# A change to a kernel

A Trainium2 kernel in raw Bass. Each change is traced through the code before it is run; then its result is given, and at the end why.

## The inputs

From the reference program:

~~~python
D_MODEL = 1024
BATCH = 1
SEQ = 256
DEPTH = 2
HEAD_DIM = 64
BRANCH_WIDTH = 256
N_HEADS_A = 4
IDX_HEADS = 4
IDX_DIM = 32
TOPK_MAX = 256
N_GROUPS_B = 4
GROUP_DIM_B = 64
CHUNK = 128
N_HEADS_C = 4
CONV_WIDTH = 3
Q_BLOCK = 128
ROPE_THETA = 10000.0
N_BRANCH = 4
N_EXPERT_GROUPS = 4
EXPERTS_PER_GROUP = 8
N_EXPERTS = N_EXPERT_GROUPS * EXPERTS_PER_GROUP
TOPK_IN_GROUP = 2
D_EXPERT = 256
MOE_BLOCK = 128
EPS = 1e-6
SPLIT_SIZES = (BRANCH_WIDTH, BRANCH_WIDTH, BRANCH_WIDTH,
               IDX_HEADS * IDX_DIM, IDX_DIM, IDX_HEADS,
               BRANCH_WIDTH, BRANCH_WIDTH,
               BRANCH_WIDTH, BRANCH_WIDTH, BRANCH_WIDTH,
               BRANCH_WIDTH, BRANCH_WIDTH, BRANCH_WIDTH,
               N_BRANCH * D_MODEL)
W_IN_COLS = sum(SPLIT_SIZES)
kernel_name = 'hybrid_gated_mixer_hmoe'
_drawn_inputs = setup_inputs
def setup_inputs(seed: int = 0) -> dict:
    key = jax.random.key(seed)
    ks = jax.random.split(key, 19)
    def nrm(k, shape, fan):
        return jax.random.normal(k, shape, jnp.float32) * fan ** -0.5
    def noise(k, shape, s):
        return jax.random.normal(k, shape, jnp.float32) * s
    return {
        'x': jax.random.normal(ks[0], (BATCH, SEQ, D_MODEL), jnp.float32),
        'positions': jnp.broadcast_to(jnp.arange(SEQ, dtype=jnp.int32), (BATCH, SEQ)),
        'norm1_g': 1.0 + noise(ks[1], (DEPTH, D_MODEL), 0.02),
        'w_in': nrm(ks[2], (DEPTH, D_MODEL, W_IN_COLS), D_MODEL),
        'sgu_ln_g': 1.0 + noise(ks[3], (DEPTH, BRANCH_WIDTH), 0.02),
        'sgu_ln_b': noise(ks[4], (DEPTH, BRANCH_WIDTH), 0.02),
        'w_spatial': nrm(ks[5], (DEPTH, N_GROUPS_B, CHUNK, CHUNK), CHUNK),
        'b_spatial': 1.0 + noise(ks[6], (DEPTH, N_GROUPS_B, CHUNK), 0.1),
        'conv_w': nrm(ks[7], (DEPTH, CONV_WIDTH, BRANCH_WIDTH), CONV_WIDTH),
        'w_branch': nrm(ks[8], (DEPTH, N_BRANCH, BRANCH_WIDTH, D_MODEL), BRANCH_WIDTH),
        'w_out': nrm(ks[9], (DEPTH, D_MODEL, D_MODEL), D_MODEL),
        'norm2_g': 1.0 + noise(ks[10], (DEPTH, D_MODEL), 0.02),
        'w_router_group': nrm(ks[11], (DEPTH, D_MODEL, N_EXPERT_GROUPS), D_MODEL),
        'b_router_group': noise(ks[12], (DEPTH, N_EXPERT_GROUPS), 0.01),
        'w_router_expert': nrm(ks[13], (DEPTH, D_MODEL, N_EXPERTS), D_MODEL),
        'b_router_expert': noise(ks[14], (DEPTH, N_EXPERTS), 0.01),
        'w_exp_gate': nrm(ks[15], (DEPTH, N_EXPERTS, D_MODEL, D_EXPERT), D_MODEL),
        'w_exp_up': nrm(ks[16], (DEPTH, N_EXPERTS, D_MODEL, D_EXPERT), D_MODEL),
        'w_exp_down': nrm(ks[17], (DEPTH, N_EXPERTS, D_EXPERT, D_MODEL), D_EXPERT),
        'norm_f_g': 1.0 + noise(ks[18], (D_MODEL,), 0.02),
    }
def setup_inputs(seed=0):
    import zlib
    import numpy as np
    out = dict(_drawn_inputs(seed))
    spreads = {}
    factors = {'sgu_ln_g': 3.628, 'sgu_ln_b': 3.573, 'b_router_group': 4.051, 'norm_f_g': 2.908}
    for name, (base, spread) in spreads.items():
        noise = np.random.default_rng([zlib.crc32(name.encode()), seed]).standard_normal(out[name].shape)
        drawn = base * np.exp(spread * noise) if base else spread * noise
        out[name] = __import__('jax').numpy.asarray(drawn.astype(out[name].dtype))
    for name, factor in factors.items():
        out[name] = (out[name] * factor).astype(out[name].dtype)
    return out
~~~

## The kernel

This version passes the check below. Parts that the changes do not touch are left out, as marked.

~~~python
import math
from contextlib import ExitStack
import numpy as np
import concourse.bass as bass
from concourse import mybir
F32 = mybir.dt.float32
F32R = mybir.dt.float32r
I32 = mybir.dt.int32
ACT = mybir.ActivationFunctionType
ALU = mybir.AluOpType
AX = mybir.AxisListType
D = 1024
T = 256
DEPTH = 2
P = 128
TT = T // P
C = D // P
# ... lines 18 to 22 left out
NE, NG, EG = 32, 4, 8
# ... lines 24 to 51 left out
GE = 4
GROUPS = NE // GE
SLOTS = 32
MAXPASS = T // SLOTS
# ... lines 56 to 70 left out
PG2, PBS, PCW, PBR = 0, C, C + 4, C + 10
NSMALL = PBR + NG + NE
PER_LAYER = dict(
    hi_done=2 * NU, lo_done=2 * NU, half_used=2 * NU, xn_act=1, xn_dve=1, tr_out=3, diag_ok=1, ir_mm=1, xT_mm=13, xT_hi=10, xT_lo=12,
    first=1, ws_T=1, ws_ready=1, block_out=22, rot_i=2, rot_a=2, idx_T=1, idx_out=1, rel_mm=2, rel_out=2,
    qk_T=1, qk_out=1, zc_mm=2, zc_out=2, zabs=4, zln=2, zarg=2, zexp=2, pT_mm=4, pT_out=4, pv_mm=4, y_out=4,
    conv_y=1, ln_var=1, ln_root=1, vn_dve=1, vn_done=1, sgu_mm=1, yb_done=1, yT_mm=3, yT_hi_out=4, yT_lo_out=4,
# ... lines 78 to 84 stand in the diff
          w_out, norm2_g, w_rg, b_rg, w_re, b_re, w_eg, w_eu, w_ed, norm_f_g, out):
    ctx = ExitStack()
    with ctx:
        def sb(name, shape, dt=F32):
            return ctx.enter_context(nc.sbuf_tensor(name, shape, dt))
# ... lines 90 to 98 left out
        hT_hi = over("hT_hi", [P, C, T], LATE + 4 * UNIT)
        hT_lo = over("hT_lo", [P, C, T], LATE + 5 * UNIT)
        yT_hi = over("yT_hi", [P, 2, 2, T], LATE + 6 * UNIT)
        yT_lo = over("yT_lo", [P, 2, 2, T], LATE + 6 * UNIT + HALF)
        hT = late[:, 4 * UNIT:5 * UNIT].rearrange("p (c t) -> p c t", c=C)
        x = sb("x", [P, TT, D])
        wide = sb("wide", [P, TT, D])
# ... lines 106 to 116 left out
        wr = sb("wr", [P, C, NG + NE])
# ... lines 118 to 125 left out
        slot_no = sb("slot_no", [P, SLOTS])
        slot_cur = sb("slot_cur", [P, SLOTS])
        slots_on = sb("slots_on", [P, SLOTS])
# ... lines 129 to 132 left out
        g_rows = sb("g_rows", [2 * DEPTH * C, P])
        gT = sb("gT", [P, 2 * DEPTH * C])
# ... lines 135 to 149 left out
        bdT = wide[:, 0, 0:512].rearrange("p (m t) -> p m t", m=2)
        ikT = wide[:, 0, 512:768]
# ... lines 152 to 154 left out
        merged = wide
        vn = idx
        diag = mb[:, 0:T].rearrange("p (t s) -> p t s", t=TT)
        pick = idx[:, :, 0:P]
        wpick = idx[:, :, P:2 * P]
        hG = [b_.rearrange("p (c s) -> p c s", c=C) for b_ in
# ... lines 161 to 164 left out
        hid = brf[0:SLOTS, 512:1024].rearrange("p (a f) -> p a f", a=2)
# ... lines 166 to 172 left out
        ps = ctx.enter_context(nc.psum_tensor("ps", [P, 8, 512], F32))
        def sem(name):
            return ctx.enter_context(nc.semaphore(name))
        st_loaded = [sem(f"st_loaded{i}") for i in range(MRING)]
        gu_loaded = [sem(f"gu_loaded{i}") for i in range(RP)]
        d_loaded = [sem(f"d_loaded{i}") for i in range(RD)]
        x_loaded1 = sem("x_loaded1")
        x_loaded, pos_loaded, g1_loaded, once_loaded = (sem("x_loaded"), sem("pos_loaded"), sem("g1_loaded"),
                                                        sem("once_loaded"))
        layer_loaded, gain_loaded = sem("layer_loaded"), sem("gain_loaded")
        out_stored, x_out = sem("out_stored"), sem("x_out")
        out_act, out_dve, gained = sem("out_act"), sem("out_dve"), sem("gained")
        tab, dve_c, pool_c = sem("tab"), sem("dve_c"), sem("pool_c")
        squares, root, inv_rms = sem("squares"), sem("root"), sem("inv_rms")
        hi_done, lo_done, half_used, xn_act, xn_dve = (
            sem("hi_done"), sem("lo_done"), sem("half_used"), sem("xn_act"), sem("xn_dve"))
        tr_out, diag_ok, ir_mm, gain_mm, gain_out = (
            sem("tr_out"), sem("diag_ok"), sem("ir_mm"), sem("gain_mm"), sem("gain_out"))
        xT_mm, xT_hi, xT_lo, first, ws_T = (
            sem("xT_mm"), sem("xT_hi"), sem("xT_lo"), sem("first"), sem("ws_T"))
        ws_ready, block_out, rot_i, rot_a, idx_T = (
            sem("ws_ready"), sem("block_out"), sem("rot_i"), sem("rot_a"), sem("idx_T"))
        idx_out, rel_mm, rel_out, qk_T, qk_out = (
            sem("idx_out"), sem("rel_mm"), sem("rel_out"), sem("qk_T"), sem("qk_out"))
        zc_mm, zc_out, zabs, zln, zarg = (
            sem("zc_mm"), sem("zc_out"), sem("zabs"), sem("zln"), sem("zarg"))
        zexp, pT_mm, pT_out, pv_mm, y_out = (
            sem("zexp"), sem("pT_mm"), sem("pT_out"), sem("pv_mm"), sem("y_out"))
        conv_y, ln_var, ln_root, vn_dve, vn_done = (
            sem("conv_y"), sem("ln_var"), sem("ln_root"), sem("vn_dve"), sem("vn_done"))
        sgu_mm, yb_done, yT_mm, yT_hi_out, yT_lo_out = (
            sem("sgu_mm"), sem("yb_done"), sem("yT_mm"), sem("yT_hi_out"), sem("yT_lo_out"))
        la_mm, la_max, la_exp, gate_prod, gate_sum = (
            sem("la_mm"), sem("la_max"), sem("la_exp"), sem("gate_prod"), sem("gate_sum"))
# ... lines 207 to 213 stand in the diff
        scat_T, scatT_out, gu_mm, silu_out = (
            sem("scat_T"), sem("scatT_out"), sem("gu_mm"), sem("silu_out"))
        hid_out, hid_T, hidT_out, down_mm = (
            sem("hid_out"), sem("hid_T"), sem("hidT_out"), sem("down_mm"))
        y_act, y_dve, scat_mm, x_add = sem("y_act"), sem("y_dve"), sem("scat_mm"), sem("x_add")
        x_slot, x_diff, x_pick, x_wpick, x_gath, x_hG = (
            sem("x_slot"), sem("x_diff"), sem("x_pick"), sem("x_wpick"), sem("x_gath"), sem("x_hG"))
        x_wT, x_scatT, x_load, x_gu, x_silu, x_hid = (
            sem("x_wT"), sem("x_scatT"), sem("x_load"), sem("x_gu"), sem("x_silu"), sem("x_hid"))
        x_end = sem("x_end")
        x_hT, x_hidT, x_dn, x_y, x_sc, x_sum = (
            sem("x_hT"), sem("x_hidT"), sem("x_dn"), sem("x_y"), sem("x_sc"), sem("x_sum"))
        def layer_count(layer):
            return lambda s_, v: (s_, PER_LAYER[s_.name] * layer + v)
        w_in_v = w_in.rearrange("l (c p) n -> l p c n", c=C)
        w_br_v = w_branch.rearrange("l b (k p) n -> l b p k n", p=P)
        w_out_v = w_out.rearrange("l (c p) n -> l p c n", p=P)
        w_eg_v = w_eg.rearrange("l e (p c) f -> (l e) p c f", c=C)
        w_eu_v = w_eu.rearrange("l e (p c) f -> (l e) p c f", c=C)
# ... lines 233 to 249 left out
        def load_mixer_unit(sp, u, l):
            kind = MIXER_UNITS[u]
            s = stage(u, l)
            if kind[0] == "in":
                _, c0, n, h = kind
                dst = slot(s).rearrange("p (k n) -> p k n", k=4)[:, :, 0:n]
                src = w_in_v[l][:, 4 * h:4 * h + 4, c0:c0 + n]
            elif kind[0] == "branch":
                dst = slot(s).rearrange("p (k n) -> p k n", k=2)
                src = w_br_v[l][kind[1]]
            else:
                dst = slot(s).rearrange("p (k n) -> p k n", k=2)
                src = w_out_v[l][:, 2 * kind[1]:2 * kind[1] + 2, :]
            sp.dma_start(dst, src).then_inc(st_loaded[s], 16)
# ... lines 264 to 281 left out
        def load_gate_up(sp, e, l):
            w = pair_slot(e, l)
            for part, src in enumerate((w_eg_v, w_eu_v)):
                sp.dma_start(w[:, part * UNIT:(part + 1) * UNIT].rearrange("p (c f) -> p c f", c=C),
# ... lines 286 to 303 left out
        def square_of_x(t):
            nc.scalar.activation(wide[:, t, :], x[:, t, :], ACT.Square, accum_out=ss[:, t:t + 1]).then_inc(squares, 1)
# ... lines 306 to 321 left out
        def g1_col(l, c):
            return gT[:, C * l + c:C * l + c + 1]
        def g2_col(l, c):
            return gT[:, C * (DEPTH + l) + c:C * (DEPTH + l) + c + 1]
        def keep_warm(k, bank_no):
            for _ in range(k):
                nc.tensor.matmul(ps[:, bank_no, 0:P], ones[:], ident[:], start=True, stop=True,
                                 skip_group_check=True)
        xp = [x[:, t, :].rearrange("p (q c) -> p c q", c=C) for t in range(TT)]
        xnp = [wide[:, t, :].rearrange("p (c q) -> p c q", c=C) for t in range(TT)]
        def bank(b, n=1):
            return ps[:, b, :] if n == 1 else ps[:, b:b + n, :]
        with nc.Block() as whole:
            @whole.tensor
            def _(pe):
                pe.wait_ge(pool_c, 2)
                keep_warm(13, 3)
# ... lines 339 to 342 left out
                for l in range(DEPTH):
                    L = layer_count(l)
                    mm = nc.tensor.matmul
# ... lines 346 to 349 left out
                    def three(dst, st, mv, start, stop):
                        mm(dst, st[0], mv[0], start=start, stop=False, skip_group_check=True)
                        mm(dst, st[0], mv[1], start=False, stop=False, skip_group_check=True)
                        return mm(dst, st[1], mv[0], start=False, stop=stop, skip_group_check=True)
# ... lines 354 to 363 left out
                    def in_half(v, use, layout):
# ... lines 365 to 369 left out
                        begin, end = chunks[0][0] == 0, chunks[-1][0] == C - 1
# ... lines 371 to 377 left out
                        elif layout == "transposed":
# ... lines 379 to 390 left out
                        if v < 4:
                            for c, k in chunks:
                                pe.wait_ge(*L(xT_lo, XT_GROUP_OF[c] + 1))
                                for dst, st, mv, opens in outs:
# ... lines 395 to 405 left out
                    def wide_unit(u, use, st, first_, last_):
                        for v in (2 * u, 2 * u + 1):
# ... lines 408 to 412 left out
                            for n, (hf, t) in enumerate(order):
# ... lines 414 to 419 left out
                                elif first_ and last_ and v % 2 == 1 and n == 1:
# ... lines 421 to 430 left out
                    def logits(qk, t, b0, done):
                        w = P * (t + 1)
                        for m in range(2):
                            for r in range(2):
                                ins = mm(ps[:, b0 + r, 256 * m:256 * m + w],
                                         qk[HD * r:HD * r + HD, m, P * t:P * t + P],
                                         qk[HD * r:HD * r + HD, 2 + m, 0:w], start=(m == 0), stop=True,
                                         skip_group_check=True)
# ... lines 439 to 445 left out
                    def pv(v, t, b0):
                        for s_, h in enumerate((0, 2, 1, 3)):
                            for b in range(t + 1):
                                ins = mm(ps[:, b0, HD * h:HD * h + HD], pT[:, b, s_, :],
                                         v[:, b, HD * h:HD * h + HD], start=(b == 0), stop=(b == t),
                                         skip_group_check=True)
# ... lines 452 to 459 left out
                    if l == 0:
                        pe.wait_ge(x_loaded, 16)
                        x_transposes(0, 0, C)
                        pe.wait_ge(g1_loaded, 32)
                        nc.tensor.transpose(ps[:, 2, 0:2 * DEPTH * C], g_rows[:], ident[0:2 * DEPTH * C, 0:2 * DEPTH * C])\
                            .then_inc(gain_mm, 1)
                        pe.wait_ge(x_loaded1, 16)
                        x_transposes(1, 0, C)
                    else:
                        for k in range(4):
                            pe.wait_ge(*layer_count(l - 1)(x_add, 4 * GROUPS - 3 + k))
                            x_transposes(k // 2, C // 2 * (k % 2), C // 2 * (k % 2) + C // 2)
# ... lines 472 to 479 left out
                    for t in range(TT):
                        ins = mm(ps[:, 6, P * t:P * t + P], ones[:], diag[:, t, :], start=(t == 0), stop=True,
                                 skip_group_check=True)
# ... lines 483 to 490 left out
                    for t, b0 in ((0, 4), (1, 6)):
                        w = P * (t + 1)
                        for h in range(IH):
                            dst = ps[:, 4, P * h:P * h + P] if t == 0 else ps[:, 6 + h // 2,
                                                                             T * (h % 2):T * (h % 2) + T]
                            ins = mm(dst, iqT[:, h, P * t:P * t + P], ikT[:, 0:w], start=True, stop=True,
                                     skip_group_check=True)
# ... lines 498 to 526 left out
                    for g in range(NG):
                        ins = mm(ps[:, 6, P * g:P * g + P], wsT[:, g, :], vn[:, :, HD * g:HD * g + HD],
                                 start=(g == 0), stop=True, skip_group_check=True)
# ... lines 530 to 585 left out
                    wide_unit(32, 22, m_tile(0), True, False)
                    pe.wait_ge(*L(gate_sum, 6))
                    m_transposes(4)
                    wide_unit(33, 22, m_tile(1), False, False)
                    pe.wait_ge(*L(xT_lo, 9))
# ... lines 591 to 597 stand in the diff
                            ins = nc.tensor.transpose(ps[:, 4 + 2 * t + c // 4, P * (c % 4):P * (c % 4) + P],
                                                      x[:, t, P * c:P * c + P], ident[:])
                            if c % 4 == 3:
                                ins.then_inc(xT_mm, 1)
                    for t in range(TT):
                        for c in range(C):
                            if c % 4 == 0:
                                pe.wait_ge(*(L(xT_lo, 10), L(xT_lo, 11), L(xT_lo, 12), L(xT_hi, 10))[2 * t + c // 4])
# ... lines 606 to 612 stand in the diff
                    mm(ps[:, 2, 32:96], ones[:], m0.broadcast_to([P, 2, NE]), start=False, stop=False,
                       skip_group_check=True)
# ... lines 615 to 627 stand in the diff
                    def gate_up(w, hg, i, b, done, second_half=None):
                        w = w.rearrange("p (s c f) -> p s c f", s=2, c=C)
                        for c in range(C):
                            if c == C // 2 and second_half is not None:
                                pe.wait_ge(*second_half)
                            for j in range(4):
                                ins = mm(ps[32 * j:32 * j + 32, b, 0:P], hg[:, c, SLOTS * i:SLOTS * i + SLOTS],
                                         w[:, :, c, 64 * j:64 * j + 64], start=(c == 0), stop=(c == C - 1))
                        ins.then_inc(done, 1)
                    def hid_transposes(par, done):
                        for k in range(2):
                            ins = nc.tensor.transpose(ps[:, 4, SLOTS * k:SLOTS * k + SLOTS], hid[:, par, k::2],
                                                      ident[0:SLOTS, 0:SLOTS])
                        ins.then_inc(done, 1)
                    def down(w, par, b, done):
                        w = w.rearrange("p (k d) -> p k d", k=2)
                        for k in range(2):
                            for q in range(4):
                                ins = mm(ps[32 * q:32 * q + 32, b, 0:256], hidT[:, par, k, :],
                                         w[:, k, 256 * q:256 * q + 256], start=(k == 0), stop=(k == 1))
                        ins.then_inc(done, 1)
                    def wpick_transposes(done):
                        for t in range(TT):
                            ins = nc.tensor.transpose(ps[:, 7, P * t:P * t + P], wpick[:, t, :], ident[:])
# ... lines 652 to 669 stand in the diff
                        if e >= 2:
                            pe.wait_ge(*L(y_act, e - 1))
                            pe.wait_ge(*L(y_dve, e - 1))
                        down(down_slot(e, l), e % 2, 5 + e % 2, down_mm)
                    def scatter_group(g, banks, in_turn):
                        pe.wait_ge(*L(scatT_out, g + 1))
                        pe.wait_ge(*L(y_act, GE * g + GE))
                        pe.wait_ge(*L(y_dve, GE * g + GE))
                        if g >= 1:
                            pe.wait_ge(*L(x_add, 4 * g))
                        for k in range(4):
                            t, hf = k // 2, k % 2
                            if k == 1 and g + 2 < GROUPS:
                                pe.wait_ge(*L(gath_out, 2 * (g + 2) + 1))
                            if k >= 2 and in_turn:
                                pe.wait_ge(*L(x_add, 4 * g + k - 1))
                            mm(bank(banks[k]), scatT[:, t, :], y_slots[g % 2][:, 512 * hf:512 * hf + 512],
                               start=True, stop=True).then_inc(scat_mm, 1)
                    def hid_expert(e):
                        pe.wait_ge(*L(hid_out, e + 1))
# ... lines 690 to 697 stand in the diff
                        g, i = e // GE, e % GE
                        if i == 0 and g + 1 < GROUPS:
                            gather_group(g + 1)
                        if i == 1 and g >= 1:
                            scatter_group(g - 1, (7, 0, 7, 0), True)
                        if i == 2:
                            pe.wait_ge(*L(wpick_ok, g + 1))
                            if g >= 1:
                                pe.wait_ge(*L(x_add, 4 * g - 1))
                            wpick_transposes(scat_T)
                        if e + 2 < NE:
                            gate_up_expert(e + 2)
                        if e + 1 < NE:
                            hid_expert(e + 1)
                        if e + 2 >= NE:
                            keep_warm(4, 1)
                        down_expert(e)
                        if e == NE // 2:
                            pe.wait_ge(*L(passes_ok, 1))
                            most = pe.value_load(npass[0:1, 0:1], min_val=1, max_val=MAXPASS)
                    keep_warm(4, 1)
                    scatter_group(GROUPS - 1, (7, 0, 1, 2), False)
# ... lines 720 to 725 left out
                def extra_pass():
                    n = pe.snap(extra)
                    pe.wait_ge(x_pick, n + 1)
                    gather(0, x_gath)
# ... lines 730 to 732 left out
                    for i in range(GE):
                        pe.wait_ge(x_load, 192 * n + 48 * (i + 1))
                        gate_up(x_pair, hG[0], i, 2, x_gu)
                        pe.wait_ge(x_hid, 4 * n + i + 1)
                        for k in range(2):
                            ins = mm(ps[:, 4, SLOTS * k:SLOTS * k + SLOTS], hid[:, 0, k::2],
                                     ident[0:SLOTS, 0:SLOTS], start=True, stop=True)
# ... lines 740 to 746 left out
                    for k in range(4):
                        t, hf = k // 2, k % 2
                        ins = mm(bank((7, 0, 1, 4)[k]), scatT[:, t, :], y_slots[0][:, 512 * hf:512 * hf + 512],
# ... lines 750 to 752 left out
                for l in range(DEPTH):
                    most, fork = passes[l]
                    nc.switch_bb(f"pe_more_{l}", parent=fork)
                    with pe.Fori(1, most):
                        with pe.Fori(0, GROUPS):
                            extra_pass()
                    pe.wait_ge(x_sum, pe.snap(extra))
                    keep_warm(1, 3)
# ... lines 761 to 763 left out
            def _(sp):
# ... lines 765 to 771 left out
                for l in range(DEPTH):
# ... lines 773 to 776 left out
                    for kind, e in FIRST_LOADS[l]:
# ... lines 778 to 780 left out
                        elif name == "yT":
                            sp.wait_ge(*L(half_used, 2 * NU - 4))
                        elif name in ("split", "lo0", "lo1", "hT1"):
                            sp.wait_ge(*L(half_used, 2 * NU))
                        elif name == "hT0":
# ... lines 786 to 807 left out
                    sp.wait_ge(*L(passes_ok, 1))
                    most = sp.value_load(npass[0:1, 0:1], min_val=1, max_val=MAXPASS)
                    def extra_pass(g):
                        n = sp.snap(extra)
                        for i in range(GE):
                            sp.wait_ge(x_dn, 4 * n + i + 1)
                            for part, src in enumerate((w_eg_v, w_eu_v)):
                                sp.dma_start(x_pair[:, part * UNIT:(part + 1) * UNIT]
                                             .rearrange("p (c f) -> p c f", c=C),
                                             src[l * NE + g * GE + i]).then_inc(x_load, 16)
                            sp.dma_start(x_down.rearrange("p (k d) -> p k d", k=2), w_ed_v[l * NE + g * GE + i])\
                                .then_inc(x_load, 16)
                        sp.reg_add(extra, extra, 1)
                    with sp.If(most > 1):
                        sp.wait_ge(*L(gu_mm, NE))
                        sp.wait_ge(*L(down_mm, NE))
                        with sp.Fori(1, most):
                            with sp.Fori(0, GROUPS) as g:
                                extra_pass(g)
                sp.wait_ge(*L(gu_mm, max(e for e in range(NE) if PAIRS[DEPTH - 1][e % RP] == 0) + 1))
                sp.dma_start(gain, norm_f_g.rearrange("(o n) -> o n", o=1).broadcast_to([P, D]))\
                    .then_inc(gain_loaded, 16)
                sp.wait_ge(out_dve, 1)
                sp.dma_start(out[0][P:2 * P, :], wide[:, 1, :]).then_inc(out_stored, 16)
                sp.wait_ge(out_stored, 16 * TT)
            @whole.scalar
            def _(act):
                act.dma_start(pos_i[:], positions[0].rearrange("(t p) -> p t", p=P),
                              allow_slow_non_contiguous=True).then_inc(pos_loaded, 16)
                for k, src in enumerate((norm1_g, norm2_g)):
                    act.dma_start(g_rows[DEPTH * C * k:DEPTH * C * (k + 1), :],
# ... lines 839 to 844 left out
                nc.scalar.activation(gT[:], ps[:, 2, 0:2 * DEPTH * C], ACT.Copy).then_inc(gain_out, 1)
                for l in range(DEPTH):
                    L = layer_count(l)
                    A = nc.scalar.activation
                    small = small_all[:, l, :]
# ... lines 850 to 855 left out
                    def block_evac(k, dst, b0, func=ACT.Copy, n=512):
# ... lines 857 to 860 left out
                        A(dst, ps[:, b0:b0 + 2, 0:n], func).then_inc(block_out, 1)
# ... lines 862 to 865 left out
                    def token_evac(k, dst, b0, func=ACT.Copy, n=512):
                        act.wait_ge(*L(half_used, 2 * LAST_UNIT[k] + 2))
                        for t in range(TT):
                            ins = A(dst[:, t, :], ps[:, b0 + t, 0:n], func, scale=ir[:, t:t + 1])
# ... lines 870 to 934 left out
                    A(qkT_c[:, 0:2, :], bank(0), ACT.Copy).then_inc(block_out, 1)
# ... lines 936 to 951 left out
                    A(cxT[:, 0:2, :], bank(0), ACT.Copy).then_inc(block_out, 1)
# ... lines 953 to 1014 left out
                    def mT_high(k, dst, b0):
                        for b in range(2):
                            act.wait_ge(*L(xT_mm, k + b + 2))
                            A(dst(b), ps[:, b0 + b, :], ACT.Copy).then_inc(xT_hi, 1)
# ... lines 1019 to 1037 left out
                    A(xnp[0], xp[0], ACT.Copy, scale=ir[:, 0:1]).then_inc(xn_act, 1)
# ... lines 1039 to 1045 left out
                    def hidT_of(e):
                        act.wait_ge(*L(hid_T, e + 1))
                        A(hidT[:, e % 2, :, :], ps[:, 4, 0:2 * SLOTS], ACT.Copy).then_inc(hidT_out, 1)
# ... lines 1049 to 1051 left out
                    for e in range(NE):
                        g, i = e // GE, e % GE
                        if i == 2:
                            act.wait_ge(*L(scat_T, g + 1))
                            A(scatT, ps[:, 7, 0:2 * P], ACT.Copy).then_inc(scatT_out, 1)
# ... lines 1057 to 1065 left out
                        if e == NE // 2:
                            act.wait_ge(*L(passes_ok, 1))
                            most = act.value_load(npass[0:1, 0:1], min_val=1, max_val=MAXPASS)
                    def extra_pass():
# ... lines 1070 to 1072 left out
                        for i in range(GE):
# ... lines 1074 to 1076 left out
                            A(hidT[:, 0, :, :], ps[:, 4, 0:2 * SLOTS], ACT.Copy).then_inc(x_hidT, 1)
# ... lines 1078 to 1089 left out
                for t in range(TT):
                    act.wait_ge(*layer_count(DEPTH - 1)(x_add, 4 * (GROUPS - 1) + 2 * t + 2))
# ... lines 1092 to 1095 left out
                nc.scalar.activation(wide[:, 0, :], xg[:, 0, :], ACT.Copy, scale=ir[:, 0:1]).then_inc(out_act, 1)
                act.wait_ge(out_act, 1)
                act.dma_start(out[0][0:P, :], wide[:, 0, :]).then_inc(out_stored, 16)
            @whole.gpsimd
            def _(pool):
# ... lines 1101 to 1131 left out
                def layer_load(layer):
                    for k, src in enumerate((sgu_ln_g, sgu_ln_b)):
                        pool.dma_start(lnp[:, k, :], src[layer].rearrange("(o n) -> o n", o=1)
                                       .broadcast_to([P, BW])).then_inc(layer_loaded, 16)
# ... lines 1136 to 1155 left out
                for l in range(DEPTH):
# ... lines 1157 to 1217 left out
                    nc.gpsimd.tensor_tensor(slot_cur[:], slot_no[:], ones[:, 0:SLOTS], ALU.mult).then_inc(x_slot, 1)
# ... lines 1219 to 1223 left out
                    pool.wait_ge(*L(passes_ok, 1))
                    for g in range(GROUPS):
                        pool.wait_ge(*L(pick_ok, g + 1))
                        if g >= 1:
                            pool.wait_ge(*L(scat_T, g))
# ... lines 1229 to 1231 left out
                        ins.then_inc(wpick_ok, 1)
# ... lines 1233 to 1250 left out
                    with pool.If(most > 1):
                        pool.wait_ge(*L(x_add, 4 * GROUPS))
# ... lines 1253 to 1259 left out
            def _(dve):
# ... lines 1261 to 1298 left out
                for l in range(DEPTH):
                    L = layer_count(l)
                    small = small_all[:, l, :]
# ... lines 1302 to 1343 left out
                    def select_mask(t):
                        dst = score_of[t]
                        link(V.tensor_scalar(dst, dst, TAKEN / 1.5, MASKED, ALU.is_gt, ALU.mult))
                        link(V.tensor_tensor(dst, dst, mask_a[:, P:] if t == 0 else mask_a[:], ALU.add))
                    def stick_logits(t, b0):
# ... lines 1349 to 1353 left out
                        V.scalar_tensor_tensor(zc[:, :, 0:w],
# ... lines 1355 to 1357 left out
                                               .broadcast_to([P, NH, w]), ALU.mult, ALU.add).then_inc(zc_out, 1)
# ... lines 1359 to 1450 left out
                    def gate(j, use):
                        hf = j % 2
                        dve.wait_ge(*L(block_out, use + 1))
                        dst = merged[:, :, 512 * hf:512 * hf + 512] if j < 2 else sig[:]
                        V.tensor_tensor(dst, sig[:], br[:, hf, :, :], ALU.mult).then_inc(gate_prod, 1)
                    def mT_low(k, dst, hi_part, b0):
                        for b in range(2):
                            dve.wait_ge(*L(xT_hi, k + b + 2))
                            V.tensor_tensor(dst(b), ps[:, b0 + b, :].rearrange("p (k t) -> p k t", k=2),
# ... lines 1460 to 1480 left out
                    V.tensor_tensor(wsT[:], bank(4).rearrange("p (g t) -> p g t", g=NG),
                                    incl_T[:].rearrange("p (o t) -> p o t", o=1).broadcast_to([P, NG, P]),
                                    ALU.mult).then_inc(ws_ready, 1)
                    lo(6)
                    scaled_evac(2, qkT_c[:, 2:4, :], bank(1))
# ... lines 1486 to 1489 left out
                    scaled_evac(3, bdT, bank(3))
# ... lines 1491 to 1497 left out
                    scaled_evac(4, cxT[:, 2:4, :], bank(1))
# ... lines 1499 to 1559 left out
                    for t in range(TT):
                        dve.wait_ge(*(L(mid_mm, 1), L(half_used, 2 * NU))[t])
                        for hf in range(2):
                            xs = x[:, t, 512 * hf:512 * hf + 512]
                            ins = V.tensor_tensor(xs, xs, bank(2 * hf + t), ALU.add)
# ... lines 1565 to 1567 left out
                    for k in range(3):
                        t, c0 = k // 2, 4 * (k % 2)
                        g2_part = gT[:, C * (DEPTH + l) + c0:C * (DEPTH + l) + c0 + 4]\
                            .rearrange("p (c o) -> p c o", o=1).broadcast_to([P, 4, P])
                        dve.wait_ge(*L(xT_mm, 9 + k + 1))
                        V.tensor_tensor(hT[:, c0:c0 + 4, P * t:P * t + P],
                                        bank(4 + k).rearrange("p (c s) -> p c s", c=4),
# ... lines 1575 to 1577 left out
                    V.tensor_scalar(xnp[1], xp[1], ir[:, 1:2], None, ALU.mult).then_inc(xn_dve, 1)
                    dve.wait_ge(once_loaded, 16 * SMALL_LOADS)
                    for t in range(TT):
                        dve.wait_ge(*L(route_mm, t + 1))
                        ins = V.scalar_tensor_tensor(rl[:, t, :], ps[:, t, 0:NG + NE], ir[:, t:t + 1],
                                                     small[:, PBR:PBR + NG + NE], ALU.mult, ALU.add)
# ... lines 1584 to 1588 left out
                    def bc(ap, w):
                        return ap.rearrange("p (t o) -> p t o", o=1).broadcast_to([P, TT, w])
# ... lines 1591 to 1599 left out
                    sel = r3(40, NG).rearrange("p t (g o) -> p t g o", o=1).broadcast_to([P, TT, NG, EG])
# ... lines 1601 to 1607 left out
                    V.tensor_tensor(r3(64, EG), ing, ranked[:, :, 0:1].broadcast_to([P, TT, EG]), ALU.subtract)\
# ... lines 1609 to 1615 left out
                    both4 = both.rearrange("p t (o e) -> p t o e", o=1).broadcast_to([P, TT, NG, EG])
                    V.tensor_tensor(m4, sel, both4, ALU.mult).then_inc(member_ok, 1)
                    def pick_group(g):
                        if g >= 1:
                            dve.wait_ge(*L(gath_mm, 2 * g))
                            dve.wait_ge(*L(wpick_ok, g))
                        V.tensor_tensor(pick.rearrange("p t (i s) -> p t i s", i=GE),
                                        rankm[:, :, GE * g:GE * g + GE].rearrange("p t (i o) -> p t i o", o=1)
                                        .broadcast_to([P, TT, GE, SLOTS]),
                                        slot_no[:].rearrange("p (o a s) -> p o a s", o=1, a=1)
                                        .broadcast_to([P, TT, GE, SLOTS]), ALU.is_equal).then_inc(pick_ok, 1)
# ... lines 1627 to 1634 left out
                    link(V.tensor_tensor(part, r3(16, EG), both, ALU.mult))
                    link(V.tensor_reduce(sum_e, part, AX.X, ALU.add))
                    link(V.tensor_tensor(sum_e, sum_e, sum_g, ALU.mult))
                    link(V.reciprocal(sum_e, sum_e))
                    link(V.tensor_tensor(part, part, bc(sum_e, EG), ALU.mult))
                    V.tensor_tensor(wt[:].rearrange("p t (g e) -> p t g e", g=NG), sel,
# ... lines 1641 to 1658 stand in the diff
                                                  ps[32 * j:32 * j + 32, b, 64:128], ALU.mult)
                        return ins
                    def hidden_expert(e):
                        dve.wait_ge(*L(silu_out, e + 1))
                        hidden(e % 2, 2 + e % 2).then_inc(hid_out, 1)
                    def add_group(g, banks):
                        for k in range(4):
                            t, hf = k // 2, k % 2
# ... lines 1667 to 1675 stand in the diff
                        if i == 0 and g + 1 < GROUPS:
                            gather_out(g + 1)
                        if i == 1 and g >= 1:
                            add_group(g - 1, (7, 0, 7, 0))
                        if i == GE - 1 and g + 2 < GROUPS:
                            pick_group(g + 2)
                        if e + 2 < NE:
                            hidden_expert(e + 2)
                        dve.wait_ge(*L(down_mm, e + 1))
                        for q in (2, 3):
                            ins = V.tensor_copy(y_slots[g % 2][SLOTS * i:SLOTS * i + SLOTS, 256 * q:256 * q + 256],
                                                ps[32 * q:32 * q + 32, 5 + e % 2, 0:256])
                        ins.then_inc(y_dve, 1)
                        if e == NE // 2:
                            dve.wait_ge(*L(passes_ok, 1))
                            most = dve.value_load(npass[0:1, 0:1], min_val=1, max_val=MAXPASS)
                    add_group(GROUPS - 1, (7, 0, 1, 2))
                    def extra_pass():
                        n = dve.snap(extra)
                        dve.wait_ge(x_diff, n + 1)
                        V.tensor_scalar(pick, pick, 0.0, None, ALU.is_equal).then_inc(x_pick, 1)
                        dve.wait_ge(x_gath, n + 1)
                        for b in range(2):
                            ins = gather_evac(hG[0], b)
                        ins.then_inc(x_hG, 1)
                        for i in range(GE):
# ... lines 1702 to 1704 left out
                            for q in range(4):
                                ins = V.tensor_copy(y_slots[0][SLOTS * i:SLOTS * i + SLOTS, 256 * q:256 * q + 256],
# ... lines 1707 to 1709 left out
                        for k in range(4):
                            t, hf = k // 2, k % 2
                            xs = x[:, t, 512 * hf:512 * hf + 512]
                            ins = V.tensor_tensor(xs, xs, bank((7, 0, 1, 4)[k]), ALU.add)
                        ins.then_inc(x_sum, 1)
                        dve.reg_add(extra, extra, 1)
                    with dve.If(most > 1):
                        with dve.Fori(1, most):
                            with dve.Fori(0, GROUPS):
# ... lines 1719 to 1723 left out
                for t in range(TT):
                    dve.wait_ge(*layer_count(DEPTH - 1)(x_add, 4 * (GROUPS - 1) + 2 * t + 2))
# ... lines 1726 to 1729 left out
                V.tensor_scalar(wide[:, 1, :], xg[:, 1, :], ir[:, 1:2], None, ALU.mult).then_inc(out_dve, 1)
# ... lines 1731 to 1748 left out
~~~

## The check

Each version is built for the chip and then run in the instruction-level simulator with its race detector on. The run must end, and the outputs must be finite and agree with the reference within bounds. A version can fail by a data race, a semaphore race, a deadlock, NaN or inf, wrong values, a read of memory that it has not written, or a refusal by the build. The simulator fills memory that was never written with NaN and refuses most reads of bytes that still belong to an earlier tile.

## Change 1, to the kernel above

~~~diff
--- before.py
+++ after.py
@@ -78,7 +78,7 @@
     la_mm=2, la_max=2, la_exp=2, gate_prod=8, gate_sum=6, mid_mm=1, wide_mm=4, x_mid=2,
     route_mm=2, gmax=1, gexp=1, emax=1, eexp=1, member_ok=1,
     rank_mm=1, passes_ok=1,
-    pick_ok=GROUPS, wpick_ok=GROUPS, gath_mm=2 * GROUPS, gath_out=2 * GROUPS, scat_T=GROUPS, scatT_out=GROUPS,
+    lead_mm=1, lead_out=1, pick_ok=GROUPS, wpick_ok=GROUPS, gath_mm=2 * GROUPS, gath_out=2 * GROUPS, scat_T=GROUPS, scatT_out=GROUPS,
     gu_mm=NE, silu_out=NE, hid_out=NE, hid_T=NE, hidT_out=NE, down_mm=NE, y_act=NE, y_dve=NE,
     scat_mm=4 * GROUPS, x_add=4 * GROUPS)
 def build(nc, x_in, positions, norm1_g, w_in, sgu_ln_g, sgu_ln_b, w_spatial, b_spatial, conv_w, w_branch,
@@ -207,7 +207,7 @@
         mid_mm, x_mid, route_mm, gmax = sem("mid_mm"), sem("x_mid"), sem("route_mm"), sem("gmax")
         gexp, emax, eexp, member_ok, rank_mm = (
             sem("gexp"), sem("emax"), sem("eexp"), sem("member_ok"), sem("rank_mm"))
-        passes_ok = sem("passes_ok")
+        passes_ok, lead_mm, lead_out = sem("passes_ok"), sem("lead_mm"), sem("lead_out")
         wide_mm = sem("wide_mm")
         pick_ok, wpick_ok, gath_mm, gath_out = (
             sem("pick_ok"), sem("wpick_ok"), sem("gath_mm"), sem("gath_out"))
@@ -591,7 +591,6 @@
                     wide_unit(34, 22, m_tile(2), False, False)
                     wide_unit(35, 22, m_tile(3), False, True)
                     pe.wait_ge(layer_loaded, 16 * 5 * (l + 1))
-                    keep_warm(4, 7)
                     for t in range(TT):
                         pe.wait_ge(*L(x_mid, t + 1))
                         for c in range(C):
@@ -606,7 +605,7 @@
                             ins = mm(ps[:, t, 0:NG + NE], hT[:, c, P * t:P * t + P], wr[:, c, :],
                                      start=(c == 0), stop=(c == C - 1), skip_group_check=True)
                         ins.then_inc(route_mm, 1)
-                    keep_warm(11, 7)
+                    keep_warm(8, 7)
                     pe.wait_ge(*L(member_ok, 1))
                     m0, m1 = member[:, 0:1, :], member[:, 1:2, :]
                     mm(ps[:, 2, 0:64], incl_T[:], member[:], start=True, stop=False, skip_group_check=True)
@@ -615,13 +614,13 @@
                     mm(ps[:, 2, 64:96], ones[:], m1, start=False, stop=True, skip_group_check=True)\
                         .then_inc(rank_mm, 1)
                     keep_warm(5, 7)
-                    def gather(g, dst_done):
+                    def gather(g, dst_done, s0=0):
                         for b in range(2):
                             for c in range(4):
                                 cc = 4 * b + c
                                 for t in range(TT):
-                                    ins = mm(ps[:, b, P * c:P * c + P], wide[:, t, P * cc:P * cc + P],
-                                             pick[:, t, :], start=(t == 0), stop=(t == TT - 1),
+                                    ins = mm(ps[:, b, P * c + s0:P * c + P], wide[:, t, P * cc:P * cc + P],
+                                             pick[:, t, s0:], start=(t == 0), stop=(t == TT - 1),
                                              skip_group_check=True)
                             if dst_done is gath_mm or b == 1:
                                 ins.then_inc(dst_done, 1)
@@ -652,18 +651,27 @@
                         ins.then_inc(done, 1)
                     def gather_group(g):
                         pe.wait_ge(*L(pick_ok, g + 1))
-                        if g == 0:
-                            pe.wait_ge(*L(xn_act, 1))
-                            pe.wait_ge(*L(xn_dve, 1))
                         if g >= 3:
                             pe.wait_ge(*L(x_add, 4 * (g - 2)))
-                        gather(g, gath_mm)
+                        gather(g, gath_mm, SLOTS if g == 0 else 0)
+                    def gather_lead():
+                        pe.wait_ge(*L(pick_ok, 1))
+                        pe.wait_ge(*L(xn_act, 1))
+                        pe.wait_ge(*L(xn_dve, 1))
+                        for c in range(C):
+                            for t in range(TT):
+                                ins = mm(ps[:, 4, SLOTS * c:SLOTS * c + SLOTS], wide[:, t, P * c:P * c + P],
+                                         pick[:, t, 0:SLOTS], start=(t == 0), stop=(t == TT - 1), skip_group_check=True)
+                        ins.then_inc(lead_mm, 1)
                     def gate_up_expert(e):
                         pe.wait_ge(*gu_loads(e, l))
-                        if e % GE == 0:
+                        first_of = 1 if e < GE else 0
+                        if e == 0:
+                            pe.wait_ge(*L(lead_out, 1))
+                        elif e % GE == first_of:
                             pe.wait_ge(*L(gath_out, 2 * (e // GE) + 1))
                         gate_up(pair_slot(e, l), hG[e // GE % 2], e % GE, 2 + e % 2, gu_mm,
-                                L(gath_out, 2 * (e // GE) + 2) if e % GE == 0 else None)
+                                L(gath_out, 2 * (e // GE) + 2) if e and e % GE == first_of else None)
                     def down_expert(e):
                         pe.wait_ge(*d_loads(e, l))
                         pe.wait_ge(*L(hidT_out, e + 1))
@@ -690,8 +698,9 @@
                         if e >= 1:
                             pe.wait_ge(*L(hidT_out, e))
                         hid_transposes(e % 2, hid_T)
+                    gather_lead()
+                    gate_up_expert(0)
                     gather_group(0)
-                    gate_up_expert(0)
                     gate_up_expert(1)
                     hid_expert(0)
                     for e in range(NE):
@@ -1641,18 +1650,23 @@
                                     part.rearrange("p t (o e) -> p t o e", o=1)
                                     .broadcast_to([P, TT, NG, EG]), ALU.mult)
                     link(V.tensor_reduce(cnts, ps[:, 2, 64:96], AX.X, ALU.max))
+                    dve.wait_ge(*L(lead_mm, 1))
+                    V.tensor_tensor(hG[0][:, :, 0:SLOTS], ps[:, 4, 0:C * SLOTS].rearrange("p (c s) -> p c s", c=C),
+                                    small[:, PG2:PG2 + C].rearrange("p (c o) -> p c o", o=1).broadcast_to([P, C, SLOTS]),
+                                    ALU.mult).then_inc(lead_out, 1)
                     beyond = prod32.rearrange("p t g e -> p (t g e)")[:, 0:MAXPASS]
                     link(V.tensor_tensor(beyond, cnts.broadcast_to([P, MAXPASS]), limits[:], ALU.is_gt))
                     link(V.tensor_reduce(cnts, beyond, AX.X, ALU.add))
                     V.tensor_copy(npass[:], cnts[0:1, :]).then_inc(passes_ok, 1)
-                    def gather_evac(dst, b):
-                        return V.tensor_tensor(dst[:, 4 * b:4 * b + 4, :], bank(b).rearrange("p (c s) -> p c s", c=4),
+                    def gather_evac(dst, b, s0=0):
+                        return V.tensor_tensor(dst[:, 4 * b:4 * b + 4, s0:],
+                                               bank(b).rearrange("p (c s) -> p c s", c=4)[:, :, s0:],
                                                small[:, PG2 + 4 * b:PG2 + 4 * b + 4]
-                                               .rearrange("p (c o) -> p c o", o=1).broadcast_to([P, 4, P]), ALU.mult)
+                                               .rearrange("p (c o) -> p c o", o=1).broadcast_to([P, 4, P - s0]), ALU.mult)
                     def gather_out(g):
                         for b in range(2):
                             dve.wait_ge(*L(gath_mm, 2 * g + b + 1))
-                            gather_evac(hG[g % 2], b).then_inc(gath_out, 1)
+                            gather_evac(hG[g % 2], b, SLOTS if g == 0 else 0).then_inc(gath_out, 1)
                     def hidden(par, b):
                         for j in range(4):
                             ins = V.tensor_tensor(hid[:, par, 64 * j:64 * j + 64], silu[32 * j:32 * j + 32, par, :],
@@ -1667,9 +1681,9 @@
                             dve.wait_ge(*L(scat_mm, 4 * g + k + 1))
                             xs = x[:, t, 512 * hf:512 * hf + 512]
                             V.tensor_tensor(xs, xs, bank(banks[k]), ALU.add).then_inc(x_add, 1)
+                    hidden_expert(0)
                     gather_out(0)
                     pick_group(1)
-                    hidden_expert(0)
                     hidden_expert(1)
                     for e in range(NE):
                         g, i = e // GE, e % GE
~~~

### Trace

**Step 1. The hunks in order.**
- `PER_LAYER`: adds `lead_mm=1, lead_out=1`.
- Semaphores: allocates `lead_mm` and `lead_out`.
- PE: removes `keep_warm(4, 7)` before the x transposes.
- PE: `keep_warm(11, 7)` after routing becomes 8.
- PE `gather`: gains `s0`, which narrows the output in banks 0 and 1 and the `pick` columns.
- PE `gather_group`: loses the `xn_act`/`xn_dve` waits and uses s0=32 for group 0. New `gather_lead` writes bank 4, columns 0:256. `gate_up_expert` gets new waits.
- PE prologue: lead, gate_up 0, gather 0, gate_up 1, hid 0.
- DVE: evacuates bank 4 to `hG[0][:, :, 0:32]` before the `beyond` operations. `gather_evac` and `gather_out` take `s0`.
- DVE prologue: `hidden_expert(0)` moves ahead of `gather_out(0)`.

**Step 2. Semaphore arithmetic.** `layer_count` looks up `PER_LAYER[s_.name]`, and both names are present with value 1. `gather_lead` runs once per layer and increments `lead_mm` once, on its last matmul. The DVE increments `lead_out` once. Layer 0 therefore waits for 1 and layer 1 for 2. Each semaphore has a single incrementer. The extra pass touches neither, because it calls `gather(0, x_gath)`. Two more semaphores on the visible list stay below the 256 on the core, of which some are reserved.

**Step 3. Removed warm-up matmuls.** They write only bank 7, and no result is read from it. The wait above them, `layer_loaded`, stays. The transposes that follow still wait for `x_mid`. The later keep_warm on bank 7 comes after the route loop's fourth wait, `L(xT_hi, 10)`, which covers the bank 7 reader. Nothing depended on the count.

**Step 4. Is bank 4 free when the lead writes it?** Bank 4 last held the t=0, c=0..3 transposes, which the DVE reads at k=0 (`bank(4 + k)`). The route loop waits `L(xT_lo, 10)` before its first c, on the same PE queue and ahead of the lead. The next writer is `hid_transposes`, inside `hid_expert(0)` behind `hid_out >= 1`. That needs `silu_out` 1, then `gu_mm` 1, then `lead_out`. The DVE has finished reading bank 4 by then. While it reads, PE is held at `pe.wait_ge(*L(lead_out, 1))`, so there is no collision.

**Step 5. Lead contents.** For c=0..7, bank 4 columns 32c:32c+32 take t=0 with start and t=1 without. The Trainium skill's page "PSUM — Partial Sum Buffer" says that a starting matmul clears the written bits of the whole bank and not its data. The two matmuls of one c are adjacent, so c=1's start clears bits for a finished region only. The data of c=0 stays. The evacuation reads 8×32 columns, all written. Output `[P, 8, 32]`, PSUM input `[P, 8, 32]` and gain `small[:, 0:8]` broadcast to the same shape all match. One input is in PSUM, which VectorE allows.

**Step 6. Inputs of the lead.** It waits `pick_ok` 1, `xn_act` 1 and `xn_dve` 1, exactly the waits taken from `gather_group(0)`, and runs earlier on PE. The call `pick_group(0)` is not printed. The only gap between its definition and the lead evacuation is lines 1627 to 1634 (the other printed calls are for 1 and g+2), and the old prologue also needed it. If it were after the new `lead_mm` wait it would have to be among the printed lines, and it is not. No cycle forms there.

**Step 7. Bank 2: does gate_up 0 overwrite counts too soon?** Expert 0 writes bank 2 in all four quadrants. `cnts` is reduced from `ps[:, 2, 64:96]`. Previously `gath_out` 1 ordered this. Now `lead_out` does, and its instruction follows `link(V.tensor_reduce(cnts, ps[:, 2, 64:96], ...))` on the DVE queue. VectorE is strict FIFO, and the linked reduction is waited for if `link` has its evident meaning. The rank columns 0:64 feed `rankm`, which `pick_group(0)` uses earlier. The remaining `beyond` operations read SBUF only. Bank 2 is safe.

**Step 8. Narrowed group 0.** Output is columns 128c+32:128c+128, 96 wide, and `pick[:, t, 32:]` is 96 wide. Banks 0 and 1 held routing logits, read before `pick_ok`. `gather_evac` slices `[:, :, 32:]` on both sides and broadcasts to P-s0=96. Columns 0:32 of each block, unwritten by this gather, are not read. The DVE writes slots 32..127 of `hG[0]`, PE reads slots 0..31 for expert 0, and these are disjoint bytes. Groups 1..7 and the extra pass use s0=0.

**Step 9. gate_up waits.**
- e=0: `lead_out` only. `if e and ...` yields None, so there is no second-half wait, and the lead covers c=0..7.
- e=1: first_of=1, 1%4=1, so it waits `gath_out` 1 and, at c=4, `gath_out` 2.
- e=2,3: no wait, but PE has passed `gath_out` 2 already.
- e=4: first_of=0, so it waits `gath_out` 3 and 4. e=5: none.
- e=28: it waits 15 and 16, equal to 2*GROUPS.

All slots are covered.

**Step 10. Can the reordered queues lock?** PE: lead, gate_up 0 (needs lead_out), gather 0 (`pick_ok` 1), gate_up 1 (`gath_out` 2), hid 0 (`hid_out` 1). DVE: lead evacuation, passes_ok, hidden 0 (`silu_out` 1), gather_out 0 (`gath_mm` 1, 2), pick 1 (`gath_mm` 2, `wpick_ok` 1), hidden 1. ACT needs `gu_mm` 1 for silu 0, already given before gather 0. PE's gather 0 does not wait for the hidden product. Pool waits `passes_ok`, which comes after the lead evacuation and needs nothing from Pool. `wpick_ok` 1 follows. No cycle appears. The ACT prologue is left out but unchanged.

**Step 11. Later reuse.** `pick_group(1)` waits `gath_mm` 2. The lead precedes those matmuls, which complete in program order, so its reads of `pick` are finished. gather 1 at e=0 writes banks 0 and 1 after gate_up 1 waited for `gath_out` 2. gate_up 2 rewrites bank 2 after hid 0 waited for `hid_out` 1.

**Step 12. Storage overlays.** The base buffers of `hG`, `silu` and `prod32` are in omitted lines. The lead now writes `hG[0]` before `beyond` writes `prod32`, and silu 0 and hidden 0 can start with less DVE work done. An overlap of `hG[0]` or `silu` with `prod32`, `cnts` or `limits` would be harmful. No printed line shows one: `hid` lies in `brf[0:32, 512:1024]`, and `pick` in `idx`. This stays as residual risk.

**Step 13. Weighing.** No fault follows from the printed lines. The riskiest access is expert 0's early write of bank 2, closed by `pe.wait_ge(*L(lead_out, 1))` behind the linked count reduction. The forecast is that the version passes, with the unseen overlays as the main doubt.

Verdict before the run: it passes the check (chance of passing: 86 in 100).

### Result

The version passed the check. It also gave the right result on a Trainium2 chip.

## Why change 1 passed

A near version failed with a data race:

~~~text
PsumBankConflict: PSUM bank conflict (core 0): PE WRITE(ps) and the earlier DVE READ(ps) both use PSUM bank 2, partitions 0-31, and nothing orders them: the earlier instruction is DVE instruction #275 and engine PE is only synchronized with DVE instructions through #274.
Prior Instruction I-9890 : DVE TensorReduce out=[dt.float32@br_set+1792:[[2048, 128], [1, 1]]] in=[dt.float32@ps_set+1088:[[4096, 128], [1, 32]]] op=AluOpType.max axis=AxisListType.X  update:S[dve_c]++1
[cut]
~~~

From that version to this one:

~~~diff
--- before.py
+++ after.py
@@ -1650,9 +1650,9 @@
                                     part.rearrange("p t (o e) -> p t o e", o=1)
                                     .broadcast_to([P, TT, NG, EG]), ALU.mult)
+                    link(V.tensor_reduce(cnts, ps[:, 2, 64:96], AX.X, ALU.max))
                     dve.wait_ge(*L(lead_mm, 1))
                     V.tensor_tensor(hG[0][:, :, 0:SLOTS], ps[:, 4, 0:C * SLOTS].rearrange("p (c s) -> p c s", c=C),
                                     small[:, PG2:PG2 + C].rearrange("p (c o) -> p c o", o=1).broadcast_to([P, C, SLOTS]),
                                     ALU.mult).then_inc(lead_out, 1)
-                    link(V.tensor_reduce(cnts, ps[:, 2, 64:96], AX.X, ALU.max))
                     beyond = prod32.rearrange("p t g e -> p (t g e)")[:, 0:MAXPASS]
                     link(V.tensor_tensor(beyond, cnts.broadcast_to([P, MAXPASS]), limits[:], ALU.is_gt))
~~~

The change breaks most easily at PSUM bank 2. `gate_up_expert(0)` used to wait for `gath_out`, signalled in `gather_out(0)`, behind the count reduction. It now waits for `lead_out` only, then writes bank 2 in all four quadrants.

The order is kept by `link(V.tensor_reduce(cnts, ps[:, 2, 64:96], AX.X, ALU.max))` standing before the lead evacuation that increments `lead_out`. With the reduction behind that increment, the near version failed: PE wrote bank 2, partitions 0-31, while DVE #275, the TensorReduce, was known to PE only through #274. #274 is likely the evacuation carrying `lead_out`, and the PE write likely expert 0's j=0 matmul; the message names neither.

The rule comes from the message and the skill's PSUM page: two engines on one bank and quadrant need an order, even at different columns. The columns do overlap here as well: the reduction reads 64:96 and `gate_up` writes 0:128.

The other new accesses also close. Bank 4 is freed by `L(xT_lo, 10)` and held by `lead_out` until evacuated. Slots 0 to 31 and 32 to 127 of `hG[0]` are disjoint, and expert 1 waits for both `gath_out` halves.

The trace in hindsight. Step 7 decided it: it asked whether expert 0 overwrites the counts and closed this with `lead_out` behind the linked reduction, the very order the near version lacks. The recounted waits agree: expert 1 takes 1 and 2, expert 4 takes 3 and 4, expert 28 takes 15 and 16.

Step 6 inferred the place of `pick_group(0)`, step 7 the meaning of `link` and the use of the rank columns, step 10 the ACT waits, all from left-out lines. Step 12 left the overlays of `hG[0]`, `silu` and `prod32` open; the pass shows no clash that the checker detects, and the chip run gave the right result.

To carry over. When a consumer's wait moves to an earlier semaphore, list every read of the PSUM bank it overwrites and check that each stands before the new increment on the reading engine, including reads unrelated to the data being signalled.
